# A change to a kernel

A Trainium2 kernel in Tile for eight cores. Each change is traced through the code before it is run; then its result is given, and at the end why.

## The inputs

From the reference program:

~~~python
D_MODEL = 2048
BATCH = 1
SEQ = 256
DEPTH = 1
DA_HEADS = 8
DA_HEAD_DIM = 64
DA_V_DIM = 2 * DA_HEAD_DIM
DA_QK_WIDTH = DA_HEADS * 2 * DA_HEAD_DIM
DA_V_WIDTH = DA_HEADS * DA_V_DIM
ROPE_THETA = 500000.0
ROPE_DIM = DA_HEAD_DIM // 4
Q_BLOCK = 128
RW_HEADS = 16
RW_HEAD_DIM = 64
RW_WIDTH = RW_HEADS * RW_HEAD_DIM
DECAY_LORA = 64
AAA_LORA = 64
GATE_LORA = 160
GN_EPS = 64e-5
N_BRANCH = 2
N_EXPERTS = 16
EXPERT_FF = 1024
CAPACITY_FACTOR = 2
RMS_EPS = 1e-6
DA_COLS = 2 * DA_QK_WIDTH + DA_V_WIDTH
RW_COLS = 3 * RW_WIDTH + 2 * DECAY_LORA + 2 * AAA_LORA + GATE_LORA
GATE_COLS = N_BRANCH * D_MODEL
IN_COLS = DA_COLS + RW_COLS + GATE_COLS
RW_SPLITS = tuple(int(v) for v in np.cumsum(
    [RW_WIDTH, RW_WIDTH, RW_WIDTH, DECAY_LORA, DECAY_LORA, AAA_LORA, AAA_LORA]))
kernel_name = "hybrid_diffattn_rwkv7_ecmoe_encoder"
~~~

## The kernel

This version passes the check below. Parts that the changes do not touch are left out, as marked.

~~~python
import numpy as np
import ml_dtypes
from concourse import mybir
import concourse.bass as bass
AF = mybir.ActivationFunctionType
OP = mybir.AluOpType
AX = ("core_a", "core_b", "hbm")
BF = mybir.dt.bfloat16
F32 = mybir.dt.float32
XA = mybir.AxisListType.X
ALL = [list(range(8))]
CDEC = float(np.exp(-0.5))
def input_shard_spec():
# ... lines 14 to 16 left out
    spec["r_k"] = (None, AX, None)
    for n in ("w2_f", "w2_b", "a2_f", "a2_b", "g2", "w_branch_a", "w_branch_b", "w_out"):
        spec[n] = col
    spec["w_router"] = (None, AX, None)
# ... lines 21 to 23 left out
def _consts():
    i = np.arange(128)
    eye = np.eye(128)
    blk = (i[:, None] // 64 == i[None] // 64).astype(np.float64)
    up = (i[:, None] < i[None]).astype(np.float64)
    lo = up.T
    mr = np.zeros((2, 2, 128, 128))
    mr[0, 0], mr[0, 1] = up, up + eye
    mr[1, 0], mr[1, 1] = lo, lo + eye
    ml = np.zeros((7, 2, 128, 128))
    for l in range(7):
        b = 1 << l
        same = (i[:, None] // (2 * b) == i[None] // (2 * b)) & (i[:, None] // b != i[None] // b)
# ... lines 37 to 43 stand in the diff
    ang = t[:, None].astype(np.float32) * inv[None]
    cs = np.stack([np.cos(ang), np.sin(ang)], 1).reshape(2, 128, 16).transpose(1, 0, 2).reshape(128, 32)
    iota = np.tile(np.arange(1, 33)[None], (128, 1))
    slot = (i % 32 + 1)[:, None]
    cf = np.concatenate([eye, blk / 64.0, cs, iota, slot], axis=1).astype(np.float32)
    rep = np.zeros((16, 8, 128))
    for r in range(8):
        for q in range(128):
            rep[2 * r + (q // 32) % 2, r, q] = 1
    rep = rep.reshape(16, 1024).astype(ml_dtypes.bfloat16)
    return cb, cf, rep, np.eye(16).astype(ml_dtypes.bfloat16)
def kernel(tc, ins, outs):
    nc = tc.nc
    pid = nc.sync.partition_id()
    cb_np, cf_np, rep_np, e16_np = _consts()
    cb_d, cf_d, rep_d, e16_d = (nc.inline_tensor(a, name=n) for a, n in ((cb_np, "cbt"), (cf_np, "cft"), (rep_np, "rept"), (e16_np, "e16t")))
    x, out = ins["x"][0], outs[0][0]
    wi = ins["w_in"][0]
    ld = nc.sync.dma_start
    ld2 = nc.sync.dma_start
    V, S, G, PE = nc.vector, nc.scalar, nc.gpsimd, nc.tensor
    ctx = []
    def pool(name, bufs, psum=False):
        p = tc.psum_pool(name=name, bufs=bufs) if psum else tc.sbuf_pool(name=name, bufs=bufs, reuse_waits="tile")
        ctx.append(p)
# ... lines 69 to 78 stand in the diff
        return cur[0].tile([p] + list(shape), dt, name=name or f"t{cnt[0]}")
    def TR(shape, dt, tag, bufs, p=128):
        cnt[0] += 1
        return cur[0].tile([p] + list(shape), dt, name=f"r{cnt[0]}", tag=tag, bufs=bufs)
    def BIG(shape, dt=BF):
        cnt[0] += 1
        return res.tile([128] + list(shape), dt, name=f"b{cnt[0]}", tag="big", bufs=4)
# ... lines 86 to 136 stand in the diff
    for q in range(4):
        want(("lo", q), [4, 416], wi[:, 6144:6560].rearrange("(p k) f -> p k f", k=16)[:, 4 * q:4 * q + 4, :])
    for n in (1, 0, 2):
        want_w(("rw", n), 3072 + 1024 * n, 128)
    for n in range(3):
        want_w(("da", n), 1024 * n, 128)
    for n in range(2):
        src = wi[:, bass.ds(pid * 256 + 6560 + 2048 * n, 256)].rearrange("(p k) f -> p k f", k=16)
        for half in range(2):
            want(("g", 2 * n + half), [8, 256], src[:, 8 * half:8 * half + 8, :])
    for n, nm in enumerate(("w_branch_a", "w_branch_b")):
        want(("br", n), [8, 256], ins[nm][0].rearrange("(k p) f -> p k f", p=128))
    for half in range(2):
        want(("wo", half), [8, 256], ins["w_out"][0].rearrange("(k p) f -> p k f", p=128)[:, 8 * half:8 * half + 8, :])
    srcs = {}
    for e in range(2):
        srcs[("g", e)] = ins["w_gate_e"][0, e].rearrange("(p k) f -> p k f", k=16)
        srcs[("u", e)] = ins["w_up_e"][0, e].rearrange("(p k) f -> p k f", k=16)
    for kk in range(8):
        for m in "gu":
            for e in range(2):
                want((m, e, kk), [2, 1024], srcs[(m, e)][:, 2 * kk:2 * kk + 2, :])
    for p_ in range(2):
# ... lines 160 to 198 stand in the diff
    V.tensor_scalar(out=omu[:], in0=vc[:], scalar1=-1.0, scalar2=1.0, op0=OP.mult, op1=OP.add)
    mu2 = T([2], F32, "mu2", p=32)
    V.tensor_scalar(out=mu2[:, 0:1], in0=mug2[:], scalar1=0.5, scalar2=None, op0=OP.mult)
    V.tensor_scalar(out=mu2[:, 1:2], in0=mug2[:], scalar1=-1.0, scalar2=1.0, op0=OP.mult, op1=OP.add)
    eps_rms = T([1], F32, "eps_rms")
    V.memset(eps_rms[:], 1e-6)
    eps_gn = T([1], F32, "eps_gn")
# ... lines 206 to 212 stand in the diff
    def rsqrt_cols(dst, src, n, scale, eps):
        t = T([n], F32)
# ... lines 215 to 233 stand in the diff
            mm(ps[:], wf(k)[:, c0:c0 + width], xT[:, k, :], k == 0, k == 15)
# ... lines 235 to 249 stand in the diff
    proj_mix(lambda k: wt["rw", 2][:, k, :], 0, 128, hmu[:, 11:12], omu[:, 11:12], pv[:])
    twd = T([256], BF, "twd")
    S.activation(out=twd[:], in_=wdm[:], func=AF.Tanh)
    wap = [PS([2, 256]) for d in range(2)]
    for d in range(2):
        mm(wap[d][:, 1, :], a2s[64 * d:64 * d + 64, :], adm[64 * d:64 * d + 64, :])
    for d in range(2):
        mm(wap[d][:, 0, :], w2s[64 * d:64 * d + 64, :], twd[64 * d:64 * d + 64, :])
    sw = TR([2, 256], F32, "x2", 10)
    ag = TR([2, 256], F32, "x2", 10)
# ... lines 260 to 267 stand in the diff
    S.activation(out=gds2[:], in_=gdm2[:], func=AF.Sigmoid)
    ggp = PS([256])
    mm(ggp[:], g2a[:], gds[:], True, False)
# ... lines 271 to 289 stand in the diff
    Lv = Ls[:].rearrange("p d (c t) -> p d c t", c=2)
    Lc = TR([2, 2, 128], F32, "x2", 10)
    Ec = TR([2, 2, 128], F32, "x2", 10)
    V.tensor_tensor(out=Lc[:], in0=Lv, in1=Lv[:, :, :, 63:64].to_broadcast([128, 2, 2, 128]), op=OP.subtract)
    V.tensor_tensor(out=Ec[:], in0=Lc[:], in1=sw[:].rearrange("p d (c t) -> p d c t", c=2), op=OP.subtract)
    fs = T([2], F32, "fs")
    V.tensor_tensor(out=fs[:], in0=Ls[:, :, 191], in1=Ls[:, :, 63], op=OP.subtract)
    S.activation(out=fs[:], in_=fs[:], func=AF.Exp, scale=-CDEC)
    e1, e2, e3 = (TR([2, 256], F32, "x2", 10) for n in range(3))
    fl = lambda t, d: t[:, d, :, :].rearrange("p c t -> p (c t)")
    for d, (sa, sr, sb) in enumerate((((Ec, -1), (Lc, -1), (Lc, 1)), ((Lc, 1), (Ec, 1), (Ec, -1)))):
        for dst, (src, sg) in ((e1, sa), (e2, sr), (e3, sb)):
            S.activation(out=dst[:, d, :], in_=fl(src, d), func=AF.Exp, scale=sg * CDEC)
    b2 = lambda t: t[:, None, :].to_broadcast([128, 2, 256])
    AR = T([2, 2, 2, 128], BF, "AR")
    bt, kt = T([2, 256], BF, "bt"), T([2, 256], BF, "kt")
    kd, tb = TR([2, 256], F32, "x2", 10), TR([2, 256], F32, "x2", 10)
    oka = T([1], F32, "oka")
    V.tensor_scalar(out=oka[:], in0=ck_a, scalar1=-1.0, scalar2=1.0, op0=OP.mult, op1=OP.add)
    V.tensor_scalar(out=kd[:], in0=ag[:], scalar1=ck_a, scalar2=oka[:], op0=OP.mult, op1=OP.add)
    V.tensor_tensor(out=kd[:], in0=kd[:], in1=b2(pk), op=OP.mult)
    c2 = lambda t: t.rearrange("p (c t) -> p c t", c=2)
# ... lines 312 to 319 stand in the diff
    V.scalar_tensor_tensor(out=bon[:], in0=ksum[:], scalar=crk, in1=pr[:], op0=OP.mult, op1=OP.mult)
    bps = PS([256])
    mm(bps[:], blkb, bon[:])
    bv = T([256], F32, "bv")
    V.tensor_tensor(out=bv[:], in0=bps[:], in1=pv[:], op=OP.mult)
    pvb = T([256], BF, "pvb")
    S.activation(out=pvb[:], in_=pv[:], func=AF.Copy)
    vtp = PS([2, 128], BF)
    for c in range(2):
        PE.transpose(vtp[:, c, :], pvb[:, 128 * c:128 * c + 128], ident)
    vt = T([2, 128], BF, "vt")
    V.tensor_copy(out=vt[:], in_=vtp[:])
    bkp = PS([2, 2, 128], BF)
    for d in range(2):
        PE.transpose(bkp[:, d, 0, :], bt[:, d, 128 * d:128 * d + 128], ident)
# ... lines 335 to 428 stand in the diff
    S.activation(out=y[:], in_=yps[:], func=AF.Copy)
    mps = PS([256])
    mm(mps[:], blk64, y[:])
    yc, ysq = TR([256], F32, "x1", 5), TR([256], F32, "x1", 5)
    V.tensor_tensor(out=yc[:], in0=y[:], in1=mps[:], op=OP.subtract)
    S.activation(out=ysq[:], in_=yc[:], func=AF.Square)
# ... lines 435 to 442 stand in the diff
    yb = T([256], BF, "yb")
    V.tensor_tensor(out=yb[:], in0=yc[:], in1=gg[:], op=OP.mult)
    def allgather(dst, src, pat, name):
        with tc.collective(replica_groups=ALL, shared_outs=[dst], sems=1, stream=name) as cc:
# ... lines 447 to 463 stand in the diff
    V.tensor_reduce(out=qss[:], in_=qsq[:], axis=XA, op=OP.add)
    nh8 = T([8], F32, "nh8")
    V.memset(nh8[:], -0.5)
    qrs = T([8], F32, "qrs")
    V.tensor_scalar(out=qrs[:], in0=qss[:], scalar1=1.0 / 64, scalar2=1e-6, op0=OP.mult, op1=OP.add)
    G.tensor_tensor(out=qrs[:], in0=qrs[:], in1=nh8[:], op=OP.pow)
    V.tensor_tensor(out=qk8, in0=qk8, in1=qrs[:, :, None].to_broadcast([128, 8, 64]), op=OP.mult)
    qn = T([2, 4, 64], BF, "qn")
    for tt in range(2):
        V.tensor_tensor(out=qk[:, tt].rearrange("p (a b) c -> p a b c", a=2), in0=qk[:, tt].rearrange("p (a b) c -> p a b c", a=2),
                        in1=bcv[:, 0:2, None, :].to_broadcast([128, 2, 2, 64]), op=OP.mult)
    V.tensor_copy(out=qn[:].rearrange("p a b c -> p (a b) c"), in_=qk8)
    cosb = cs[:, :, None, 0:8].to_broadcast([128, 2, 4, 8])
    sinb = cs[:, :, None, 8:16].to_broadcast([128, 2, 4, 8])
    x1, x2 = qk[:, :, :, 0:8], qk[:, :, :, 8:16]
    ra, rb, rc, rd = (T([2, 4, 8], F32) for _ in range(4))
    G.tensor_tensor(out=ra[:], in0=x1, in1=cosb, op=OP.mult)
    G.tensor_tensor(out=rb[:], in0=x2, in1=sinb, op=OP.mult)
    G.tensor_tensor(out=rc[:], in0=x2, in1=cosb, op=OP.mult)
# ... lines 483 to 489 stand in the diff
    qT = T([2, 256], BF, "qT")
    V.tensor_copy(out=qT[:], in_=qtp[:].rearrange("p a b c -> p a (b c)"))
    lam = T([4], F32, "lam")
    lpr = T([2, 64], F32, "lpr")
    V.tensor_tensor(out=lpr[:], in0=bcv[:, 2:6, :].rearrange("p (a b) c -> p a b c", b=2)[:, :, 0, :], in1=bcv[:, 2:6, :].rearrange("p (a b) c -> p a b c", b=2)[:, :, 1, :], op=OP.mult)
    V.tensor_reduce(out=lam[:, 0:2], in_=lpr[:], axis=XA, op=OP.add)
    S.activation(out=lam[:, 0:2], in_=lam[:, 0:2], func=AF.Exp)
    V.tensor_tensor(out=lam[:, 2:3], in0=lam[:, 1:2], in1=lam[:, 0:1], op=OP.subtract)
# ... lines 498 to 504 stand in the diff
        mx = T([2], F32)
# ... lines 506 to 512 stand in the diff
        V.reciprocal(out=sm[:], in_=sm[:])
        V.tensor_tensor(out=sm[:, 1:2], in0=sm[:, 1:2], in1=lam[:, 3:4], op=OP.mult)
# ... lines 515 to 526 stand in the diff
    osq = T([2, 128], F32, "osq")
    G.tensor_tensor(out=osq[:], in0=oa[:], in1=oa[:], op=OP.mult)
    oss = T([2], F32, "oss")
    V.tensor_reduce(out=oss[:], in_=osq[:], axis=XA, op=OP.add)
    ors = T([2], F32, "ors")
# ... lines 532 to 558 stand in the diff
        for j in range(2):
            ps = PS([256])
            for r_ in range(8):
                mm(ps[:], wt["br", n][:, r_, 128 * j:128 * j + 128], src[:, r_, :], r_ == 0, r_ == 7)
            V.tensor_tensor(out=md[:, j, :], in0=ps[:], in1=gt[:, n, j, :], op=OP.mult)
    V.tensor_tensor(out=mg[:], in0=m1[:], in1=m2[:], op=OP.add)
    pump(2)
    mall = BIG([8, 2, 256])
    allgather(mall[:], mg[:], "R p a f -> S p R a f", "mg")
    h32 = T([2, 256], F32, "h32")
    hb = T([2, 256], BF, "hb")
    pl = T([2, 17], F32, "pl")
    hj = T([256], F32, "hj")
    for tt in range(2):
        ps = PS([256])
        for kk in range(16):
            mm(ps[:], mall[:, kk // 2, kk % 2, 128 * tt:128 * tt + 128], wt["wo", kk // 8][:, kk % 8, :], kk == 0, kk == 15)
# ... lines 576 to 582 stand in the diff
    V.tensor_copy(out=fcol[:], in_=fps[:])
    wrg = T([2, 16], F32, "wrg")
    V.tensor_tensor(out=wrg[:], in0=wr[:], in1=fcol[:, :, None].to_broadcast([128, 2, 16]), op=OP.mult)
    hT = T([2, 256], F32, "hT")
    htp = PS([2, 256])
    for tt in range(2):
        for j in range(2):
            PE.transpose(htp[:, j, 128 * tt:128 * tt + 128], h32[:, tt, 128 * j:128 * j + 128], identf)
    S.activation(out=hT[:], in_=htp[:], func=AF.Copy)
    lps = PS([2, 16])
    for tt in range(2):
        for j in range(2):
            mm(lps[:, tt, :], hT[:, j, 128 * tt:128 * tt + 128], wrg[:, j, :], j == 0, j == 1)
    V.tensor_copy(out=pl[:, :, 0:16], in_=lps[:])
    hall = BIG([2, 8, 256])
# ... lines 598 to 603 stand in the diff
    rs = T([2], F32, "rs")
    rsqrt_cols(rs[:], lg[:, :, 16], 2, 1.0 / 2048, 1e-6)
    lgt = T([2, 16], F32, "lgt")
    V.tensor_tensor(out=lgt[:], in0=lg[:, :, 0:16], in1=rs[:, :, None].to_broadcast([128, 2, 16]), op=OP.mult)
    lmx = T([2], F32, "lmx")
    V.tensor_reduce(out=lmx[:], in_=lgt[:], axis=XA, op=OP.max)
    V.tensor_tensor(out=lgt[:], in0=lgt[:], in1=lmx[:, :, None].to_broadcast([128, 2, 16]), op=OP.subtract)
    S.activation(out=lgt[:], in_=lgt[:], func=AF.Exp)
    lsm = T([2], F32, "lsm")
    V.tensor_reduce(out=lsm[:], in_=lgt[:], axis=XA, op=OP.add)
    V.reciprocal(out=lsm[:], in_=lsm[:])
    V.tensor_tensor(out=lgt[:], in0=lgt[:], in1=lsm[:, :, None].to_broadcast([128, 2, 16]), op=OP.mult)
    afp = PS([256], p=16)
    for tt in range(2):
# ... lines 618 to 624 stand in the diff
        V.max(out=m8[:], in_=prv[:])
        V.match_replace(out=wk[i][:], in_to_replace=m8[:], in_values=prv[:], imm_value=-1.0)
        prv = wk[i]
    selm = T([256], F32, "selm", p=16)
    V.tensor_scalar(out=selm[:], in0=prv[:], scalar1=0.0, scalar2=None, op0=OP.is_lt)
    pos = T([256], F32, "pos", p=16)
    V.tensor_tensor_scan(out=pos[:], data0=onesb[0:16, :], data1=selm[:], initial=0.0, op0=OP.mult, op1=OP.add)
    posm = T([256], BF, "posm", p=16)
    V.tensor_tensor(out=posm[:], in0=pos[:], in1=selm[:], op=OP.mult)
    pmp = PS([2, 2])
    for tt in range(2):
        mm(pmp[:, tt, :], posm[:, 128 * tt:128 * tt + 128], esel[:])
    pm = T([2, 2], F32, "pm")
    V.tensor_copy(out=pm[:], in_=pmp[:])
    oh = T([4, 32], F32, "oh")
    V.tensor_tensor(out=oh[:], in0=iota32[:, None, :].to_broadcast([128, 4, 32]), in1=pm[:].rearrange("p a b -> p (a b)")[:, :, None].to_broadcast([128, 4, 32]), op=OP.is_equal)
    oh4 = oh[:].rearrange("p (a b) c -> p a (b c)", a=2)
    sel = T([2, 64], BF, "sel")
    V.tensor_tensor(out=sel[:], in0=oh4, in1=rs[:, :, None].to_broadcast([128, 2, 64]), op=OP.mult)
    xe = T([16, 64], BF, "xe")
    for q in range(2):
        ps = PS([8, 64])
        for kq in range(8):
            k = 8 * q + kq
            for tt in range(2):
# ... lines 650 to 656 stand in the diff
            for m, ps in (("g", pg), ("u", pu)):
                for fh in range(2):
                    for e in range(2):
                        j = 2 * fh + e
                        mm(ps[32 * j:32 * j + 32, :], xe[:, k, 32 * e:32 * e + 32], wt[m, e, kk][:, k2, 512 * fh:512 * fh + 512], k == 0, k == 15, tile_position=(0, 32 * j))
        pump(4)
    affb = T([256], BF, "affb", p=16)
    V.tensor_copy(out=affb[:], in_=aff[:])
    C = T([8, 256], BF, "C")
    for r_ in range(8):
        pcs = PS([2, 256])
        mm(pcs[:, 0, :], rep[:, r_, :], posm[:])
        mm(pcs[:, 1, :], rep[:, r_, :], affb[:])
        ab = TR([256], BF, "ab", 2)
        S.activation(out=ab[:], in_=pcs[:, 1, :], func=AF.Copy)
        V.scalar_tensor_tensor(out=C[:, r_, :], in0=pcs[:, 0, :], scalar=slotc, in1=ab[:], op0=OP.is_equal, op1=OP.mult)
    sg = T([512], F32, "sg")
    S.activation(out=sg[:], in_=pg[:], func=AF.Silu)
    hid = T([512], BF, "hid")
    V.tensor_tensor(out=hid[:], in0=sg[:], in1=pu[:], op=OP.mult)
    hdp = PS([4, 128], BF)
    for c in range(4):
        PE.transpose(hdp[:, c, :], hid[:, 128 * c:128 * c + 128], ident)
# ... lines 680 to 686 stand in the diff
                for e in range(2):
                    j = 2 * dh + e
                    mm(yp[32 * j:32 * j + 32, :], hdT[:, c, 64 * fh + 32 * e:64 * fh + 32 * e + 32], wt["d", p_, e, kt_ // 2][:, kt_ % 2, 512 * dh:512 * dh + 512], kt_ == 0, kt_ == 7, tile_position=(0, 32 * j))
        pump(8)
        ye = T([512], BF, f"ye{p_}")
        S.activation(out=ye[:], in_=yp[:], func=AF.Copy)
        yeall = BIG([8, 512])
        allgather(yeall[:], ye[:], "R p f -> S p R f", f"ye{p_}")
        for tt in range(2):
            ot = TR([1024], BF, "ot", 2)
            for dh in range(2):
                ps = PS([512])
                rr = slice(64 * dh, 64 * dh + 64)
                for r_ in range(8):
                    mm(ps[:], C[rr, r_, 128 * tt:128 * tt + 128], yeall[rr, r_, :], r_ == 0, r_ == 7)
                c0 = 1024 * p_ + 512 * dh
                V.tensor_tensor(out=ot[:, 512 * dh:512 * dh + 512], in0=ps[:], in1=hall[:, tt].rearrange("p r f -> p (r f)")[:, c0:c0 + 512], op=OP.add)
            ld(out=out[128 * tt:128 * tt + 128, 1024 * p_:1024 * p_ + 1024], in_=ot[:])
    for p in reversed(ctx):
        p.__exit__(None, None, None)
~~~

## The check

Each version is built for the chip and then run in the instruction-level simulator with its race detector on. The run must end, and the outputs must be finite and agree with the reference within bounds. A version can fail by a data race, a semaphore race, a deadlock, NaN or inf, wrong values, a read of memory that it has not written, or a refusal by the build. The simulator fills memory that was never written with NaN and refuses most reads of bytes that still belong to an earlier tile. Tile gives a tile its slot at its first write; tiles of one tag take their slots in the order in which the code first writes them, while other ready work may be reordered; a deadlock over slots is found when the kernel is built. The race detector takes semaphore waits and drains, with what follows from them, as order. Queue order serves between TensorE's matmuls and transposes, except in the row-tile case below; on another engine it does not order a compute instruction's write after an earlier compute instruction's read, whatever the distance. It also counts as data races, when nothing orders them, two engines on one PSUM bank and 32-partition quadrant, reads included; two matmuls from different row tiles of one tiling mode into one bank and quadrant; and two Pool instructions in which different Q7 cores both read or both write the same 16 partitions, the cores being counted from each operand's start partition. A wait on an engine's compute instruction covers its earlier compute instructions. Most reads of SBUF or PSUM bytes last written under another tensor's name are refused, padding included.

## Change 1, to the kernel above

~~~diff
--- before.py
+++ after.py
@@ -37,7 +37,8 @@
         ml[l, 0] = same * lo
         ml[l, 1] = same * up
     m0t = np.stack([ml[0, 0].T, ml[0, 1].T])
-    parts = [eye, blk] + [mr[d, k] for d in range(2) for k in range(2)] + [ml[l, d] for l in range(7) for d in range(2)] + [m0t[0], m0t[1]]
+    pk = lambda l, d: ml[l, d].reshape(128, 64 >> l, 2, 1 << l)[:, :, d, :].reshape(128, 64)
+    parts = [eye, blk] + [mr[d, k] for d in range(2) for k in range(2)] + [m0t[0], m0t[1]] + [pk(l, d) for l in range(1, 7) for d in range(2)]
     cb = np.concatenate(parts, axis=1).astype(ml_dtypes.bfloat16)
     t = np.arange(256)
     inv = (500000.0 ** (-(np.arange(0, 16, 2, dtype=np.float32) / 16))).astype(np.float32)
@@ -69,10 +70,10 @@
         return p.__enter__()
     res = pool("res", 1)
     cur = [res]
-    NSLOT = 20
+    NSLOT, NSLOT2 = 19, 12
     wp = pool("wp", NSLOT)
     pp = pool("pp", 6, True)
-    pa = pool("pa", 2, True)
+    pf = pool("pf", 2, True)
     cnt = [0]
     def T(shape, dt=F32, name=None, p=128):
         cnt[0] += 1
@@ -86,51 +87,57 @@
     def PS(shape, dt=F32, p=128):
         cnt[0] += 1
         return pp.tile([p] + list(shape), dt, name=f"ps{cnt[0]}", tag="ps")
-    def PA(shape, dt=F32, p=128):
+    def PF(shape, dt=F32, p=128):
         cnt[0] += 1
-        return pa.tile([p] + list(shape), dt, name=f"pa{cnt[0]}", tag="pa")
-    def W(shape):
+        return pf.tile([p] + list(shape), dt, name=f"pf{cnt[0]}", tag="pf")
+    def W(shape, p=None):
         cnt[0] += 1
-        return wp.tile([128] + list(shape), BF, name=f"w{cnt[0]}", tag="w")
+        return (p or wp).tile([128] + list(shape), BF, name=f"w{cnt[0]}", tag="w")
     def mm(o, l, r, start=True, stop=True, **kw):
         return PE.matmul(o, l, r, start=start, stop=stop, skip_group_check=True, **kw)
     xs = BIG([2, 2048])
     for tt in range(2):
         ld(out=xs[:, tt, :], in_=x[128 * tt:128 * tt + 128, :])
-    cb = T([22, 128], BF, "cb")
+    cb = T([1792], BF, "cb")
+    ld(out=cb[:, 0:256], in_=cb_d[:, 0:256])
+    ident, blkb = cb[:, 0:128], cb[:, 128:256]
+    lds, ldg = nc.scalar.dma_start, nc.gpsimd.dma_start
+    gn = T([2, 16], BF, "gn")
+    lds(out=gn[:, 0, :], in_=ins["attn_norm_g"][0].rearrange("(p k) -> p k", k=16))
     cf = T([321], F32, "cf")
-    ld2(out=cf[:], in_=cf_d[:, :])
-    ld2(out=cb[:], in_=cb_d[:, :].rearrange("p (a b) -> p a b", b=128))
-    ident, blkb = cb[:, 0, :], cb[:, 1, :]
+    lds(out=cf[:], in_=cf_d[:, :])
     identf, blk64 = cf[:, 0:128], cf[:, 128:256]
     cs = cf[:, 256:288].rearrange("p (a b) -> p a b", a=2)
     iota32, slotc = cf[:, 288:320], cf[:, 320:321]
-    gn = T([2, 16], BF, "gn")
-    ld2(out=gn[:, 0, :], in_=ins["attn_norm_g"][0].rearrange("(p k) -> p k", k=16))
-    ld2(out=gn[:, 1, :], in_=ins["ffn_norm_g"][0].rearrange("(p k) -> p k", k=16))
     NV = 16
     vrow = T([128], BF, "vrow", p=NV)
+    mu = ins["shift_mu"]
+    w2s, a2s = T([128], BF, "w2s"), T([128], BF, "a2s")
     for n, nm in enumerate(("w0_f", "w0_b", "a0_f", "a0_b", "k_k", "k_a", "ln_x_w", "ln_x_b")):
-        ld2(out=vrow[n:n + 1, :], in_=ins[nm][:, :])
-    ld2(out=vrow[8:9, :], in_=ins["r_k"].rearrange("a h c -> a (h c)"))
-    mu = ins["shift_mu"]
-    for n in range(3):
-        ld2(out=vrow[9 + n:10 + n, :], in_=mu[:, bass.ds(pid * 128 + 1024 * n, 128)])
-    ld2(out=vrow[12:13, :], in_=mu[:, 3072:3200])
-    ld2(out=vrow[13:14, :], in_=mu[:, 3200:3328])
-    ld2(out=vrow[14:15, :], in_=mu[:, 3328:3456])
-    ld2(out=vrow[15:16, :], in_=ins["subln_g"][:, :])
+        (lds if n < 4 else ldg)(out=vrow[n:n + 1, :], in_=ins[nm][:, :])
+    ldg(out=vrow[8:9, :], in_=ins["r_k"].rearrange("a h c -> a (h c)"))
+    ldg(out=vrow[12:15, :], in_=mu[0, 3072:3456].rearrange("(n c) -> n c", n=3))
+    ldg(out=vrow[15:16, :], in_=ins["subln_g"][:, :])
     mug2 = T([1], BF, "mug2", p=32)
-    ld2(out=mug2[:], in_=mu[0, 3456:3488].rearrange("(p o) -> p o", o=1))
+    ldg(out=mug2[:], in_=mu[0, 3456:3488].rearrange("(p o) -> p o", o=1))
+    for t, a, b in ((w2s, "w2_f", "w2_b"), (a2s, "a2_f", "a2_b")):
+        lds(out=t[0:64, :], in_=ins[a][0])
+        lds(out=t[64:128, :], in_=ins[b][0])
+    ld(out=vrow[9:12, :], in_=mu[0, 0:3072].rearrange("(n c) -> n c", n=3)[:, bass.ds(pid * 128, 128)])
+    g2a, g2b = T([128], BF, "g2a"), T([128], BF, "g2b", p=32)
     todo = []
     wt = {}
     def want(key, shape, src):
         todo.append((key, shape, src))
-    def pump(n):
+    hist = []
+    def pump(n, p=None):
         for _ in range(min(n, len(todo))):
             key, shape, src = todo.pop(0)
-            t = W(shape)
-            ld(out=t[:], in_=src)
+            t = W(shape, p)
+            i = ld(out=t[:], in_=src)
+            hist.append(i)
+            if len(hist) > 3:
+                tc.add_manual_dep(i.ins, hist[-4].ins.name, mybir.DependencyInfo(mybir.DependencyClass.Sync, mybir.DependencyReason.DATA), reason="few loads in flight")
             wt[key] = t
     def want_w(key, c0, width):
         want(key, [16, width], wi[:, bass.ds(pid * width + c0, width)].rearrange("(p k) f -> p k f", k=16))
@@ -160,39 +167,41 @@
         for kk in range(4):
             for e in range(2):
                 want(("d", p_, e, kk), [2, 1024], ins["w_down_e"][0, e].rearrange("(k p) d -> p k d", p=128)[:, 2 * kk:2 * kk + 2, 1024 * p_:1024 * p_ + 1024])
-    pump(NSLOT)
-    w2s, a2s = T([128], BF, "w2s"), T([128], BF, "a2s")
-    for t, a, b in ((w2s, "w2_f", "w2_b"), (a2s, "a2_f", "a2_b")):
-        ld2(out=t[0:64, :], in_=ins[a][0])
-        ld2(out=t[64:128, :], in_=ins[b][0])
-    g2a, g2b = T([128], BF, "g2a"), T([128], BF, "g2b", p=32)
-    ld2(out=g2a[:], in_=ins["g2"][0, 0:128, :])
-    ld2(out=g2b[:], in_=ins["g2"][0, 128:160, :])
+    pump(4)
+    ldg(out=g2a[:], in_=ins["g2"][0, 0:128, :])
+    ldg(out=g2b[:], in_=ins["g2"][0, 128:160, :])
+    pump(3)
+    ld(out=cb[:, 256:], in_=cb_d[:, 256:])
+    pump(3)
     bcv = T([6, 64], BF, "bcv")
     for n, nm in enumerate(("q_norm_g", "k_norm_g", "lambda_q1", "lambda_k1", "lambda_q2", "lambda_k2")):
-        ld2(out=bcv[:, n, :], in_=ins[nm][:, :].to_broadcast([128, 64]))
+        ldg(out=bcv[:, n, :], in_=ins[nm][:, :].to_broadcast([128, 64]))
+    pump(NSLOT - 10)
+    ldg(out=gn[:, 1, :], in_=ins["ffn_norm_g"][0].rearrange("(p k) -> p k", k=16))
     xsl = T([2, 256], BF, "xsl")
-    ld2(out=xsl[:], in_=x[:, bass.ds(pid * 256, 256)].rearrange("(a p) f -> p a f", p=128))
+    ld(out=xsl[:], in_=x[:, bass.ds(pid * 256, 256)].rearrange("(a p) f -> p a f", p=128))
     wr = T([2, 16], BF, "wr")
-    ld2(out=wr[:], in_=ins["w_router"][0].rearrange("(j p) e -> p j e", p=128))
+    ldg(out=wr[:], in_=ins["w_router"][0].rearrange("(j p) e -> p j e", p=128))
     frow = T([128], BF, "frow", p=2)
-    ld2(out=frow[:], in_=ins["ffn_norm_g"][0, bass.ds(pid * 256, 256)].rearrange("(j p) -> j p", p=128))
+    ld(out=frow[:], in_=ins["ffn_norm_g"][0, bass.ds(pid * 256, 256)].rearrange("(j p) -> j p", p=128))
     rep = T([8, 128], BF, "rep", p=16)
-    ld2(out=rep[:], in_=rep_d[:, :].rearrange("p (a b) -> p a b", b=128))
+    ldg(out=rep[:], in_=rep_d[:, :].rearrange("p (a b) -> p a b", b=128))
     esel = T([2], BF, "esel", p=16)
-    ld2(out=esel[:], in_=e16_d[:, bass.ds(pid * 2, 2)])
+    ld(out=esel[:], in_=e16_d[:, bass.ds(pid * 2, 2)])
     neghalf = T([4], F32, "neghalf")
     V.memset(neghalf[:], -0.5)
     onesb = T([256], BF, "onesb")
     V.memset(onesb[:], 1.0)
     ngf = T([2, 16], F32, "ngf")
-    V.tensor_copy(out=ngf[:], in_=gn[:])
-    vps = PS([NV], BF)
+    V.tensor_copy(out=ngf[:, 0, :], in_=gn[:, 0, :])
+    vps = PF([NV], BF)
     PE.transpose(vps[:], vrow[:], ident[0:NV, 0:NV])
     vc = T([NV], F32, "vc")
     V.tensor_copy(out=vc[:], in_=vps[:])
     W0, A0 = 0, 2
     ck_k, ck_a, clnw, clnb, crk = (vc[:, n:n + 1] for n in (4, 5, 6, 7, 8))
+    nck = T([1], F32, "nck")
+    V.tensor_scalar(out=nck[:], in0=ck_k, scalar1=-1.0, scalar2=None, op0=OP.mult)
     hmu = T([NV], F32, "hmu")
     omu = T([NV], F32, "omu")
     V.tensor_scalar(out=hmu[:], in0=vc[:], scalar1=0.5, scalar2=None, op0=OP.mult)
@@ -206,7 +215,17 @@
     V.memset(eps_gn[:], 64e-5)
     early = tc.sbuf_pool(name="early", bufs=1)
     cur[0] = early.__enter__()
-    ss = T([2], F32, "ss")
+    ZT = {}
+    xT = BIG([16, 256])
+    for k in range(16):
+        ps = PS([256], BF)
+        for tt in range(2):
+            PE.transpose(ps[:, 128 * tt:128 * tt + 128], xs[:, tt, :].rearrange("t (p k) -> t k p", k=16)[:, k, :], ident)
+        if k % 2:
+            S.activation(out=xT[:, k, :], in_=ps[:], func=AF.Copy, scale=ngf[:, 0, k:k + 1])
+        else:
+            V.tensor_scalar(out=xT[:, k, :], in0=ps[:], scalar1=ngf[:, 0, k:k + 1], scalar2=None, op0=OP.mult)
+    ss = T([4], F32, "ss")
     junk, junk2 = BIG([2048]), BIG([2048])
     S.activation(out=junk[:], in_=xs[:, 0, :], func=AF.Square, accum_out=ss[:, 0:1])
     V.scalar_tensor_tensor(out=junk2[:], in0=xs[:, 1, :], scalar=1.0, in1=xs[:, 1, :], op0=OP.mult, op1=OP.mult, accum_out=ss[:, 1:2])
@@ -215,19 +234,12 @@
         V.tensor_scalar(out=t[:], in0=src, scalar1=scale, scalar2=eps, op0=OP.mult, op1=OP.add)
         G.tensor_tensor(out=dst, in0=t[:], in1=neghalf[:, 0:n], op=OP.pow)
     rstd = T([2], F32, "rstd")
-    xn = BIG([2, 2048])
-    for tt in range(2):
-        rsqrt_cols(rstd[:, tt:tt + 1], ss[:, tt:tt + 1], 1, 1.0 / 2048, 1e-6)
-        V.tensor_scalar(out=xn[:, tt, :], in0=xs[:, tt, :], scalar1=rstd[:, tt:tt + 1], scalar2=None, op0=OP.mult)
-    xT = BIG([16, 256])
-    for k in range(16):
-        ps = PS([256], BF)
-        for tt in range(2):
-            PE.transpose(ps[:, 128 * tt:128 * tt + 128], xn[:, tt, :].rearrange("t (p k) -> t k p", k=16)[:, k, :], ident)
-        if k % 2:
-            S.activation(out=xT[:, k, :], in_=ps[:], func=AF.Copy, scale=ngf[:, 0, k:k + 1])
-        else:
-            V.tensor_scalar(out=xT[:, k, :], in0=ps[:], scalar1=ngf[:, 0, k:k + 1], scalar2=None, op0=OP.mult)
+    rsqrt_cols(rstd[:], ss[:, 0:2], 2, 1.0 / 2048, 1e-6)
+    rbp = PF([2, 128])
+    for tt in range(2):
+        mm(rbp[:, tt, :], rstd[:, tt:tt + 1].to_broadcast([128, 128]), identf)
+    rstdB = T([256], F32, "rstdB")
+    V.tensor_copy(out=rstdB[:], in_=rbp[:].rearrange("p a b -> p (a b)"))
     def proj_mix(wf, c0, width, hm, om, dst, dt=F32, func=None):
         ps = PS([256], p=width)
         for k in range(16):
@@ -235,15 +247,17 @@
         pad = TR([258], F32, "pad", 3, p=width)
         V.memset(pad[:, 0:1], 0.0)
         V.memset(pad[:, 257:258], 0.0)
-        S.activation(out=pad[:, 1:257], in_=ps[:], func=AF.Copy)
+        V.tensor_tensor(out=pad[:, 1:257], in0=ps[:], in1=rstdB[0:width, :], op=OP.mult)
         sh = TR([256], F32, "sh", 2, p=width)
         V.tensor_tensor(out=sh[:], in0=pad[:, 0:256], in1=pad[:, 2:258], op=OP.add)
         u = TR([256], F32, "u", 2, p=width)
-        S.activation(out=u[:], in_=ps[:], func=AF.Copy, scale=om)
+        S.activation(out=u[:], in_=pad[:, 1:257], func=AF.Copy, scale=om)
         V.scalar_tensor_tensor(out=dst, in0=sh[:], scalar=hm, in1=u[:], op0=OP.mult, op1=OP.add)
     wdm, adm, gdm, gdm2 = TR([256], F32, "x1", 5), T([256], BF, "adm"), TR([256], F32, "x1", 5), TR([256], F32, "x1", 5, p=32)
     proj_mix(lambda k: wt["lo", k // 4][:, k % 4, :], 0, 128, hmu[:, 12:13], omu[:, 12:13], wdm[:])
     proj_mix(lambda k: wt["lo", k // 4][:, k % 4, :], 128, 128, hmu[:, 13:14], omu[:, 13:14], adm[:])
+    proj_mix(lambda k: wt["lo", k // 4][:, k % 4, :], 256, 128, hmu[:, 14:15], omu[:, 14:15], gdm[:])
+    proj_mix(lambda k: wt["lo", k // 4][:, k % 4, :], 384, 32, mu2[:, 0:1], mu2[:, 1:2], gdm2[:])
     pr, pk, pv = T([256], F32, "pr"), T([256], F32, "pk"), T([256], F32, "pv")
     proj_mix(lambda k: wt["rw", 1][:, k, :], 0, 128, hmu[:, 10:11], omu[:, 10:11], pk[:])
     proj_mix(lambda k: wt["rw", 0][:, k, :], 0, 128, hmu[:, 9:10], omu[:, 9:10], pr[:])
@@ -260,8 +274,6 @@
     for d in range(2):
         S.activation(out=sw[:, d, :], in_=wap[d][:, 0, :], func=AF.Sigmoid, bias=vc[:, W0 + d:W0 + d + 1])
         S.activation(out=ag[:, d, :], in_=wap[d][:, 1, :], func=AF.Sigmoid, bias=vc[:, A0 + d:A0 + d + 1])
-    proj_mix(lambda k: wt["lo", k // 4][:, k % 4, :], 256, 128, hmu[:, 14:15], omu[:, 14:15], gdm[:])
-    proj_mix(lambda k: wt["lo", k // 4][:, k % 4, :], 384, 32, mu2[:, 0:1], mu2[:, 1:2], gdm2[:])
     pump(7)
     gds, gds2 = T([256], BF, "gds"), T([256], BF, "gds2", p=32)
     S.activation(out=gds[:], in_=gdm[:], func=AF.Sigmoid)
@@ -271,19 +283,17 @@
     mm(ggp[:], g2b[:], gds2[:], False, True)
     gg = T([256], F32, "gg")
     S.activation(out=gg[:], in_=ggp[:], func=AF.Copy)
-    kkr = TR([256], F32, "x1", 5)
-    V.tensor_scalar(out=kkr[:], in0=pk[:], scalar1=ck_k, scalar2=None, op0=OP.mult)
     ksq = T([256], BF, "ksq")
-    S.activation(out=ksq[:], in_=kkr[:], func=AF.Square)
+    S.activation(out=ksq[:], in_=pk[:], func=AF.Square, scale=ck_k)
     nps = PS([256])
     mm(nps[:], blkb, ksq[:])
-    nrm = TR([256], F32, "x1", 5)
-    S.activation(out=nrm[:], in_=nps[:], func=AF.Sqrt)
-    V.tensor_scalar(out=nrm[:], in0=nrm[:], scalar1=1e-12, scalar2=None, op0=OP.max)
     rn = TR([256], F32, "x1", 5)
-    V.reciprocal(out=rn[:], in_=nrm[:])
-    kkn = T([256], F32, "kkn")
-    V.scalar_tensor_tensor(out=kkn[:], in0=kkr[:], scalar=-1.0, in1=rn[:], op0=OP.mult, op1=OP.mult)
+    V.tensor_scalar(out=rn[:], in0=nps[:], scalar1=1e-24, scalar2=None, op0=OP.max)
+    S.activation(out=rn[:], in_=rn[:], func=AF.Ln)
+    S.activation(out=rn[:], in_=rn[:], func=AF.Exp, scale=-0.5)
+    kkn, kkp = T([256], F32, "kkn"), T([256], F32, "kkp")
+    V.scalar_tensor_tensor(out=kkn[:], in0=pk[:], scalar=nck[:], in1=rn[:], op0=OP.mult, op1=OP.mult)
+    S.activation(out=kkp[:], in_=kkn[:], func=AF.Copy, scale=-1.0)
     Ls = TR([2, 256], F32, "x2", 10)
     for d in range(2):
         V.tensor_tensor_scan(out=Ls[:, d, :], data0=onesb[:], data1=sw[:, d, :], initial=0.0, op0=OP.mult, op1=OP.add)
@@ -312,8 +322,8 @@
     for d in range(2):
         V.tensor_tensor(out=AR[:, d, :, 0, :], in0=c2(kkn[:]), in1=c2(e1[:, d, :]), op=OP.mult)
         V.tensor_tensor(out=AR[:, d, :, 1, :], in0=c2(pr[:]), in1=c2(e2[:, d, :]), op=OP.mult)
-    V.scalar_tensor_tensor(out=tb[:], in0=ag[:], scalar=-1.0, in1=e3[:], op0=OP.mult, op1=OP.mult)
-    V.tensor_tensor(out=bt[:], in0=tb[:], in1=b2(kkn), op=OP.mult)
+    G.tensor_tensor(out=tb[:], in0=ag[:], in1=b2(kkp), op=OP.mult)
+    V.tensor_tensor(out=bt[:], in0=tb[:], in1=e3[:], op=OP.mult)
     V.tensor_tensor(out=kt[:], in0=kd[:], in1=e3[:], op=OP.mult)
     ksum, bon = TR([256], F32, "x1", 5), T([256], BF, "bon")
     G.tensor_tensor(out=ksum[:], in0=kd[:, 0, :], in1=kd[:, 1, :], op=OP.add)
@@ -335,94 +345,102 @@
         PE.transpose(bkp[:, d, 1, :], kt[:, d, 128 * d:128 * d + 128], ident)
     bktok = T([2, 2, 128], BF, "bktok")
     V.tensor_copy(out=bktok[:], in_=bkp[:])
-    mrv = cb[:, 2:6, :].rearrange("p (d k) t -> p d k t", d=2)
-    mlv = cb[:, 6:20, :].rearrange("p (l d) t -> p l d t", d=2)
-    m0t = cb[:, 20:22, :]
-    AT = {}
-    Z, M, MT = {}, {}, {}
-    HD = [(d, h) for d in range(2) for h in range(2)]
-    for g in range(2):
-        zp = [PS([2, 128]) for h in range(2)]
-        for n, (d, h) in enumerate(HD):
+    mrv = cb[:, 256:768].rearrange("p (d k t) -> p d k t", d=2, k=2)
+    m0t = cb[:, 768:1024].rearrange("p (d t) -> p d t", d=2)
+    mlv = cb[:, 1024:1792].rearrange("p (l d t) -> p l d t", l=6, d=2)
+    ATb, ATk, M, MT = {}, {}, {}, {}
+    def amat(dst, src, d, h):
+        r = slice(64 * h, 64 * h + 64)
+        ps = PS([2, 2, 128])
+        for g in range(2):
             c = d ^ g
-            r, ts = slice(64 * h, 64 * h + 64), slice(128 * c, 128 * c + 128)
-            ps = PS([2, 2, 128])
-            mm(ps[:, 0], bt[r, d, ts], AR[r, d, c, :, :])
-            mm(ps[:, 1], kt[r, d, ts], AR[r, d, c, :, :])
-            mm(zp[h][:, d, :], AR[r, d, c, 0, :], bt[r, d, ts])
-            at = T([2, 2, 128], BF, f"at{g}{n}")
-            V.tensor_tensor(out=at[:], in0=ps[:], in1=mrv[:, d, None, :, :].to_broadcast([128, 2, 2, 128]), op=OP.mult)
-            AT[g, n] = at
-        z = TR([4, 128], BF, "z", 3)
-        bc4 = lambda m: m[:, :, None, :].to_broadcast([128, 2, 2, 128])
-        q4 = lambda t: t.rearrange("p (d h) t -> p d h t", d=2)
+            mm(ps[:, g], src[r, d, 128 * c:128 * c + 128], AR[r, d, c, :, :])
+        at = T([2, 2, 128], BF)
+        V.tensor_tensor(out=at[:], in0=ps[:], in1=mrv[:, d, None, :, :].to_broadcast([128, 2, 2, 128]), op=OP.mult)
+        dst[d, h] = at
+    for d in range(2):
+        MT[d], M[d] = T([4, 128], BF, f"MT{d}"), T([4, 128], BF, f"M{d}")
         for h in range(2):
-            V.tensor_tensor(out=q4(z[:])[:, :, h, :], in0=zp[h][:], in1=mlv[:, 0], op=OP.mult)
-        m = TR([4, 128], BF, "m", 4)
-        G.tensor_tensor(out=m[:], in0=z[:], in1=ident[:, None, :].to_broadcast([128, 4, 128]), op=OP.add)
-        mt = TR([4, 128], BF, "mt", 4)
-        for n, (d, h) in enumerate(HD):
-            G.tensor_tensor(out=mt[:, n, :], in0=AT[g, n][:, 0, 0, :], in1=m0t[:, d, :], op=OP.mult)
-        G.tensor_tensor(out=mt[:], in0=mt[:], in1=ident[:, None, :].to_broadcast([128, 4, 128]), op=OP.add)
-        M[g], MT[g] = m, mt
+            amat(ATb, bt, d, h)
+            o = MT[d][:, 2 * h:2 * h + 2, :]
+            V.tensor_tensor(out=o, in0=ATb[d, h][:, :, 0, :], in1=m0t[:, d, None, :].to_broadcast([128, 2, 128]), op=OP.mult)
+            V.tensor_tensor(out=o, in0=o, in1=ident[:, None, :].to_broadcast([128, 2, 128]), op=OP.add)
+        ps = PS([4, 128], BF)
+        for n in range(4):
+            PE.transpose(ps[:, n, :], MT[d][:, n, :], ident)
+        S.activation(out=M[d][:], in_=ps[:], func=AF.Copy)
+    def halves(t, l, k):
+        return t.rearrange("p n (q two b) -> p n q two b", two=2, b=1 << l)[:, :, :, k, :]
+    p4 = lambda t, l: t.rearrange("p n (q b) -> p n q b", b=1 << l)
     for l in range(1, 7):
-        for g in range(2):
-            zp = PS([4, 128])
+        zp = {}
+        for d in range(2):
+            ZT[l, d] = TR([4, 128], BF, f"z{d}", 2)
+            G.memset(ZT[l, d][:], 0.0)
+        for d in range(2):
+            zp[d] = PS([4, 64])
+            mh = halves(M[d][:], l, d)
             for n in range(4):
-                mm(zp[:, n, :], AT[g, n][:, 0, 0, :], M[g][:, n, :])
-            z = TR([4, 128], BF, "z", 3)
-            V.tensor_tensor(out=q4(z[:]), in0=q4(zp[:]), in1=bc4(mlv[:, l]), op=OP.mult)
-            tp = PS([4, 128])
+                mm(zp[d][:, n, :], ATb[d, n // 2][:, n % 2, 0, :], mh[:, n])
+            V.tensor_tensor(out=halves(ZT[l, d][:], l, d), in0=p4(zp[d][:], l), in1=p4(mlv[:, l - 1, d, None, :].to_broadcast([128, 4, 64]), l), op=OP.mult)
+        for d in range(2):
+            zh = halves(ZT[l, d][:], l, d)
+            mh = halves(M[d][:], l, d)
+            th = halves(MT[d][:], l, 1 - d)
+            if l < 6:
+                mp = PS([4, 64])
+                for n in range(4):
+                    mm(mp[:, n, :], MT[d][:, n, :], zh[:, n])
+                V.tensor_tensor(out=mh, in0=p4(mp[:], l), in1=mh, op=OP.add)
+            tp = PS([4, 64])
             for n in range(4):
-                mm(tp[:, n, :], z[:, n, :], MT[g][:, n, :], True, False)
-                mm(tp[:, n, :], ident, MT[g][:, n, :], False, True)
-            if l < 6:
-                mp = PS([4, 128])
-                for n in range(4):
-                    mm(mp[:, n, :], MT[g][:, n, :], z[:, n, :])
-                m = TR([4, 128], BF, "m", 4)
-                V.tensor_tensor(out=m[:], in0=mp[:], in1=M[g][:], op=OP.add)
-                M[g] = m
-            mt = TR([4, 128], BF, "mt", 4)
-            S.activation(out=mt[:], in_=tp[:], func=AF.Copy)
-            MT[g] = mt
+                mm(tp[:, n, :], ZT[l, d][:, n, :], th[:, n], True, False)
+                mm(tp[:, n, :], ident, th[:, n], False, True)
+            S.activation(out=th, in_=p4(tp[:], l), func=AF.Copy)
+        if l == 1:
+            for d in range(2):
+                for h in range(2):
+                    amat(ATk, kt, d, h)
     U = {}
     Sst = None
     for g in range(2):
         wps = [PS([2, 64]) for h in range(2)]
-        for n, (d, h) in enumerate(HD):
-            c = d ^ g
+        wsb = T([2, 2, 64], BF)
+        for h in range(2):
             r = slice(64 * h, 64 * h + 64)
-            mm(wps[h][:, d, :], AT[g, n][:, 1, 0, :], vt[:, c, r], True, g == 0)
-            if g == 1:
-                mm(wps[h][:, d, :], AR[r, d, c, 0, :], Sst[r, d, :], False, True)
-        wsb = T([4, 64], BF)
-        V.tensor_copy(out=q4(wsb[:])[:, :, 0, :], in_=wps[0][:])
-        S.activation(out=q4(wsb[:])[:, :, 1, :], in_=wps[1][:], func=AF.Copy)
-        ups = PS([4, 64])
-        for n in range(4):
-            mm(ups[:, n, :], MT[g][:, n, :], wsb[:, n, :])
-        u = T([4, 64], BF)
+            for d in range(2):
+                mm(wps[h][:, d, :], ATk[d, h][:, g, 0, :], vt[:, d ^ g, r], True, g == 0)
+                if g == 1:
+                    mm(wps[h][:, d, :], AR[r, d, d ^ g, 0, :], Sst[r, d, :], False, True)
+            if h == 0:
+                V.tensor_copy(out=wsb[:, h], in_=wps[h][:])
+            else:
+                S.activation(out=wsb[:, h], in_=wps[h][:], func=AF.Copy)
+        ups = PS([2, 2, 64])
+        for h in range(2):
+            for d in range(2):
+                mm(ups[:, h, d, :], MT[d][:, 2 * h + g, :], wsb[:, h, d, :])
+        u = T([2, 2, 64], BF)
         V.tensor_copy(out=u[:], in_=ups[:])
         U[g] = u
         if g == 0:
             sp = PS([2, 64])
-            for n, (d, h) in enumerate(HD):
+            for h in range(2):
                 r = slice(64 * h, 64 * h + 64)
-                mm(sp[r, d, :], bktok[:, d, 0, r], u[:, n, :], True, False)
-                mm(sp[r, d, :], bktok[:, d, 1, r], vt[:, d, r], False, True)
+                for d in range(2):
+                    mm(sp[r, d, :], bktok[:, d, 0, r], u[:, h, d, :], True, False)
+                    mm(sp[r, d, :], bktok[:, d, 1, r], vt[:, d, r], False, True)
             Sst = T([2, 64], BF, "Sst")
             V.tensor_tensor(out=Sst[:], in0=sp[:], in1=fs[:, :, None].to_broadcast([128, 2, 64]), op=OP.mult)
-    yps = PA([256])
+    yps = PS([256])
     for h in range(2):
         r = slice(64 * h, 64 * h + 64)
         for c in range(2):
             o = yps[r, 128 * c:128 * c + 128]
             for d in range(2):
-                g, n = d ^ c, 2 * d + h
-                at = AT[g, n]
-                mm(o, U[g][:, n, :], at[:, 0, 1, :], d == 0, False)
-                mm(o, vt[:, c, r], at[:, 1, 1, :], False, d == 1 and g == 0)
+                g = d ^ c
+                mm(o, U[g][:, h, d, :], ATb[d, h][:, g, 1, :], d == 0, False)
+                mm(o, vt[:, c, r], ATk[d, h][:, g, 1, :], False, d == 1 and g == 0)
                 if g == 1:
                     mm(o, Sst[r, d, :], AR[r, d, c, 1, :], False, d == 1)
     y = TR([256], F32, "x1", 5)
@@ -435,8 +453,8 @@
     vps2 = PS([256])
     mm(vps2[:], blk64, ysq[:])
     sd = TR([256], F32, "x1", 5)
-    S.activation(out=sd[:], in_=vps2[:], func=AF.Sqrt, bias=eps_gn[:])
-    V.reciprocal(out=sd[:], in_=sd[:])
+    S.activation(out=sd[:], in_=vps2[:], func=AF.Ln, bias=eps_gn[:])
+    S.activation(out=sd[:], in_=sd[:], func=AF.Exp, scale=-0.5)
     V.tensor_tensor(out=yc[:], in0=yc[:], in1=sd[:], op=OP.mult)
     V.tensor_scalar(out=yc[:], in0=yc[:], scalar1=clnw, scalar2=clnb, op0=OP.mult, op1=OP.add)
     V.tensor_tensor(out=yc[:], in0=yc[:], in1=bv[:], op=OP.add)
@@ -447,17 +465,17 @@
             (recv,) = cc.sems
             inc = cc.remote_dma_broadcast_einops(dst, src, remote_sem=recv, repeat=pat)
             cc.wait_inc(recv, inc, acquire=[dst])
-    qk = TR([2, 4, 64], F32, "x2", 10)
+    qk = TR([2, 4, 64], F32, "a2", 4)
     va = T([2, 128], BF, "va")
     for tt in range(2):
-        ps = PS([3, 128])
+        ps = PF([3, 128])
         for n in range(3):
             for k in range(16):
                 mm(ps[:, n, :], xT[:, k, 128 * tt:128 * tt + 128], wt["da", n][:, k, :], k == 0, k == 15)
-        V.tensor_copy(out=qk[:, tt].rearrange("p a b -> p (a b)"), in_=ps[:, 0:2, :].rearrange("p a b -> p (a b)"))
-        S.activation(out=va[:, tt, :], in_=ps[:, 2, :], func=AF.Copy)
+        V.tensor_scalar(out=qk[:, tt].rearrange("p a b -> p (a b)"), in0=ps[:, 0:2, :].rearrange("p a b -> p (a b)"), scalar1=rstd[:, tt:tt + 1], scalar2=None, op0=OP.mult)
+        S.activation(out=va[:, tt, :], in_=ps[:, 2, :], func=AF.Copy, scale=rstd[:, tt:tt + 1])
     pump(3)
-    qsq = TR([8, 64], F32, "x2", 10)
+    qsq = TR([8, 64], F32, "a2", 4)
     qk8 = qk[:].rearrange("p a b c -> p (a b) c")
     G.tensor_tensor(out=qsq[:], in0=qk8, in1=qk8, op=OP.mult)
     qss = T([8], F32, "qss")
@@ -483,7 +501,7 @@
     G.tensor_tensor(out=rd[:], in0=x1, in1=sinb, op=OP.mult)
     V.tensor_tensor(out=qn[:, :, :, 0:8], in0=ra[:], in1=rb[:], op=OP.subtract)
     V.tensor_tensor(out=qn[:, :, :, 8:16], in0=rc[:], in1=rd[:], op=OP.add)
-    qtp = PS([2, 2, 128], BF)
+    qtp = PF([2, 2, 128], BF)
     for tt in range(2):
         for n in range(2):
             PE.transpose(qtp[:, n, tt, :], qn[:, tt, 2 * n:2 * n + 2, :].rearrange("p a b -> p (a b)"), ident)
@@ -498,7 +516,7 @@
     V.tensor_scalar(out=lam[:, 3:4], in0=lam[:, 2:3], scalar1=-0.2, scalar2=None, op0=OP.add)
     oa = T([2, 128], F32, "oa")
     for tt in range(2):
-        sp = [PS([256]) for s in range(2)]
+        sp = [PF([256]) for s in range(2)]
         for s in range(2):
             r = slice(64 * s, 64 * s + 64)
             mm(sp[s][:], qT[r, 0, 128 * tt:128 * tt + 128], qT[r, 1, :])
@@ -506,7 +524,7 @@
         for s in range(2):
             V.tensor_reduce(out=mx[:, s:s + 1], in_=sp[s][:], axis=XA, op=OP.max)
         V.tensor_scalar(out=mx[:], in0=mx[:], scalar1=-0.125, scalar2=None, op0=OP.mult)
-        es = TR([2, 256], F32, "x2", 10)
+        es = TR([2, 256], F32, "a2", 4)
         sm = T([2], F32)
         for s in range(2):
             S.activation(out=es[:, s, :], in_=sp[s][:], func=AF.Exp, bias=mx[:, s:s + 1], scale=0.125, accum_out=sm[:, s:s + 1])
@@ -515,12 +533,12 @@
         V.tensor_scalar(out=es[:, 1, :], in0=es[:, 1, :], scalar1=sm[:, 1:2], scalar2=None, op0=OP.mult)
         aa = T([256], BF)
         V.scalar_tensor_tensor(out=aa[:], in0=es[:, 0, :], scalar=sm[:, 0:1], in1=es[:, 1, :], op0=OP.mult, op1=OP.add)
-        atp = PS([2, 128], BF)
+        atp = PF([2, 128], BF)
         for kt_ in range(2):
             PE.transpose(atp[:, kt_, :], aa[:, 128 * kt_:128 * kt_ + 128], ident)
         aT = T([2, 128], BF)
         S.activation(out=aT[:], in_=atp[:], func=AF.Copy)
-        op_ = PS([128])
+        op_ = PF([128])
         for kt_ in range(2):
             mm(op_[:], aT[:, kt_, :], va[:, kt_, :], kt_ == 0, kt_ == 1)
         V.tensor_copy(out=oa[:, tt, :], in_=op_[:])
@@ -532,27 +550,32 @@
     rsqrt_cols(ors[:], oss[:], 2, 1.0 / 128, 1e-6)
     on = T([2, 128], BF, "on")
     V.tensor_tensor(out=on[:], in0=oa[:], in1=ors[:, :, None].to_broadcast([128, 2, 128]), op=OP.mult)
-    otp = PS([2, 128], BF)
+    otp = PF([2, 128], BF)
     for tt in range(2):
         PE.transpose(otp[:, tt, :], on[:, tt, :], ident)
     ya = T([256], BF, "ya")
     sg8 = T([1], F32, "sg8")
     V.tensor_scalar(out=sg8[:], in0=vc[:, 15:16], scalar1=0.8, scalar2=None, op0=OP.mult)
     S.activation(out=ya[:], in_=otp[:].rearrange("p a b -> p (a b)"), func=AF.Copy, scale=sg8[:])
+    graw = res.tile([128, 2, 2, 256], BF, name="graw")
+    for n in range(2):
+        for j in range(2):
+            ps = PF([256])
+            for k in range(16):
+                mm(ps[:], wt["g", 2 * n + k // 8][:, k % 8, 128 * j:128 * j + 128], xT[:, k, :], k == 0, k == 15)
+            V.tensor_tensor(out=graw[:, n, j, :], in0=ps[:], in1=rstdB[:], op=OP.mult)
+    pump(4)
     yall = BIG([2, 8, 256])
     yaall, yball = yall[:, 0], yall[:, 1]
     allgather(yaall, ya[:], "R p f -> S p R f", "ya")
     allgather(yball, yb[:], "R p f -> S p R f", "yb")
     early.__exit__(None, None, None)
+    wp2 = pool("wp2", NSLOT2)
     cur[0] = pool("late", 1)
-    gt = T([2, 2, 256], BF, "gt")
-    for n in range(2):
-        for j in range(2):
-            ps = PS([256])
-            for k in range(16):
-                mm(ps[:], wt["g", 2 * n + k // 8][:, k % 8, 128 * j:128 * j + 128], xT[:, k, :], k == 0, k == 15)
-            S.activation(out=gt[:, n, j, :], in_=ps[:], func=AF.Sigmoid)
-    pump(4)
+    pump(NSLOT2, wp2)
+    V.tensor_copy(out=ngf[:, 1, :], in_=gn[:, 1, :])
+    gt = graw
+    S.activation(out=gt[:], in_=graw[:], func=AF.Sigmoid)
     mg = T([2, 256], BF, "mg")
     m1, m2 = T([2, 256], F32, "m1"), T([2, 256], F32, "m2")
     for n, (src, md) in enumerate(((yaall, m1), (yball, m2))):
@@ -576,7 +599,6 @@
         V.tensor_tensor(out=h32[:, tt, :], in0=ps[:], in1=xsl[:, tt, :], op=OP.add)
         S.activation(out=hj[:], in_=h32[:, tt, :], func=AF.Square, accum_out=pl[:, tt, 16:17])
     pump(2)
-    V.tensor_copy(out=hb[:], in_=h32[:])
     fps = PS([2], BF)
     PE.transpose(fps[:], frow[:], ident[0:2, 0:2])
     fcol = T([2], F32, "fcol")
@@ -598,6 +620,7 @@
     plall = T([8, 34], F32, "plall")
     plf = pl[:].rearrange("p a b -> p (a b)")
     allgather(plall[:], plf, "R p f -> S p R f", "pl")
+    V.tensor_copy(out=hb[:], in_=h32[:])
     allgather(hall[:], hb[:], "R p a f -> S p a R f", "hb")
     lg = T([2, 17], F32, "lg")
     V.tensor_reduce(out=lg[:].rearrange("p a b -> p (a b)"), in_=plall[:].rearrange("p r f -> p f r"), axis=XA, op=OP.add)
@@ -618,7 +641,7 @@
         PE.transpose(afp[:, 128 * tt:128 * tt + 128], lgt[:, tt, :], identf)
     aff = T([256], F32, "aff", p=16)
     V.tensor_copy(out=aff[:], in_=afp[:])
-    wk = [T([256], F32, f"wk{i}", p=16) for i in range(4)]
+    wk = [T([256], F32, f"wk{i}", p=16) for i in range(2)] * 2
     prv = aff
     for i in range(4):
         m8 = T([8], F32, p=16)
@@ -650,7 +673,7 @@
                 lhs = hall[:, tt].rearrange("p r f -> p (r f)").rearrange("t (p k) -> t k p", k=16)[:, k, :]
                 mm(ps[:, kq, :], lhs, sel[:, tt, :], tt == 0, tt == 1)
         V.tensor_tensor(out=xe[:, 8 * q:8 * q + 8, :], in0=ps[:], in1=ngf[:, 1, 8 * q:8 * q + 8, None].to_broadcast([128, 8, 64]), op=OP.mult)
-    pg, pu = PA([512]), PA([512])
+    pg, pu = PF([512]), PF([512])
     for kk in range(8):
         for k2 in range(2):
             k = 2 * kk + k2
@@ -680,7 +703,7 @@
     hdT = T([4, 128], BF, "hdT")
     V.tensor_copy(out=hdT[:], in_=hdp[:])
     for p_ in range(2):
-        yp = PA([512])
+        yp = PF([512])
         for kt_ in range(8):
             fh, c = kt_ // 4, kt_ % 4
             for dh in range(2):
~~~

### Trace

1. The hunks, in order.
- Constants: `cb` is repacked into 256 + 512 + 256 + 12·64 = 1792 columns.
- Pools: `wp` goes from 20 to 19 slots, `NSLOT2` = 12 is new, and `pa` becomes `pf` (2 banks).
- Loads: spread over SP, ACT and Pool. `pump` gains a pool argument and a dependency on the load three back.
- RMS norm: `xT` takes raw `xs`, and `rstd` is applied later through `rstdB`, in `proj_mix`, `qk`, `va` and `graw`.
- `kkn`, `kkp` and `sd` use Ln and Exp. `tb` moves to Pool.
- Doubling: regrouped by direction, in-place `M`/`MT`, half-width products, zeroed `z0`/`z1`.
- Attention moves to PF and tag `a2`. Gates go to `graw`. `wp2` opens after `early`. `hb` and `wk` change.

2. Constants. Does the packed mask select the right columns? `ml[l, d].reshape(128, 64 >> l, 2, 1 << l)[:, :, d, :]` keeps half d of each pair of blocks. For d=0 the mask is `same * lo`: row in the second half, column in the first, so half 0 holds every nonzero column. For d=1 it is half 1. Views 256:768, 768:1024 and 1024:1792 match the order of `parts`, and l−1 indexes levels 1 to 6.

3. Doubling algebra. With b = 2^l, the old update was z = mask(A·M), M += M·z, MT += zᵀ·MT. M is block diagonal at width b; the mask keeps z's columns in half d, so M·z changes only those columns; `mh` is half d. In MT the change sits in columns of half 1−d; `th = halves(MT[d][:], l, 1 - d)`. The stationary `ZT[l, d][:, n, :]` is read in full, so its other half must be defined: `G.memset(ZT[l, d][:], 0.0)` precedes the VectorE write of half d. At l=1 there are 32 blocks of 2 columns per matrix, at l=3 8 of 8, at l=6 1 of 64, always 64 columns. At l=6 `mp` is skipped; M is not read afterwards.

4. Is MT overwritten before `mp` reads it? `mp` and `tp` are both written before `S.activation(out=th, ...)`, and Tile tracks the WAR on `MT[d]`. Index n = 2h+g agrees in `ATb[d, n // 2][:, n % 2]`, in `MT[d][:, 2 * h + g, :]` and in `U[g][:, h, d, :]`. The level-0 base is MT = I + masked Aᵀ, and M is its transpose. `ATk` is made at l=1, before `wps` and `yps` use it.

5. Operand shapes. `zp[d][:, n, :]` is [128, 64] while the moving operand is [128, q, b], 64 elements in the same order. Is that legal? Counts agree and each access fits one start plus step/count pairs. The printed lines show no shape check in the builder, so this stays a small risk. Strided VectorE and ScalarE operands have three free dims, of which n and q merge (q·2b = 128).

6. PSUM. 6 + 2 = 8 banks. Apart from `amat` at l=1, the level loop holds zp0, zp1, mp, tp, mp, tp: six at most. PF: `sp` takes both banks, and `atp` waits for the `es` reads. `pg` and `pu` take both, and `yp` waits for `sg`/`hid`, which need nothing from `yp`. Each `amat` bank receives one row tile (r fixed by h). In `tp` the start/stop pairs run one column block at a time, so a later start clears only bits of finished columns, as the Trainium skill's PSUM page describes. `sp` and `yps` keep the same sequential form.

7. Deferred norm. `rbp[m, n] = Σ_k rstd[k]·I[k, n] = rstd[n]`, so `rstdB` is a per-token row on every partition. `pad` takes it before the shift, so neighbours carry their own token's scale, and `u` now reads `pad`. `qk` and `va` have tokens on partitions and use the rstd column. `graw` is scaled before Sigmoid. Every xT consumer is covered. VectorE takes one PSUM input in each case.

8. Norms. max(nps, 1e-24), then exp(−0.5·ln) gives at most 1e12, the old limit. `tb` = ag·kkp, times e3, equals (−ag·e3)·kkn. The input of `sd` is at least eps. Pool touches only SBUF there, all from partition 0.

9. Loads. All accesses using `pid` (`vrow[9:12]`, `xsl`, `frow`, `esel`, weights) remain on `ld`, the queue that owns the register. `vrow` rows: 0–3 ACT, 4–8 Pool, 9–11 SP, 12–15 Pool; all 16 are written before the transpose. `gn[:, 1]` is loaded before the late `ngf[:, 1]` copy.

10. Weight slots. There are 18 + 32 + 16 = 66 loads. The first 19 come from 4+3+3+9. pump(7) reuses four `lo` and three `rw`, all read by then (the gate projections moved ahead), making 26; then 29, 33, and 45 with `wp2`, then 47 and 49. The expert loop gives 53, 57, 61. At kk=3 only three of the four tiles freed are in `wp` (the fourth, `("u",1,3)`, is in `wp2`). Does load 65 deadlock? It needs `("u",1,6)`, released at kk=6; load 66 needs a kk=7 tile. Matmuls of kk=4 to 7 need loads up to 50, issued earlier, and other ready work may pass. The added dependency points backwards in load order. No cycle follows.

11. SBUF in bytes. `res`: BIG 32768, `cb` 3584, `cf` 1312, `graw` 2048 and small ones, about 46272. `wp`: 19·4096 = 77824. `early`: `x2` 20480, `a2` 8192, `x1` 5120, pad/sh/u 7264, `ATb`/`ATk` 8192, M/MT 4096, z 4096 and the rest, about 87424. Total about 211520 against about 208 KiB. It fits by roughly 1.3 KiB, with small tiles rounded to 32 bytes. Late: 49152 plus about 37 KiB is below `early`.

12. Reuse. BIG: xs, xT, junk, junk2, then `yall` in a released slot; xT's last read is `graw`, before the exit. `graw` is in `res`, so it survives. `rstdB` and `rstd` have no reads after the exit. `wk` alternates two tiles; each step reads the other one, and the last result is `wk[1]`. `hb` is still written before its allgather.

13. Weighing. No order, slot or value fault follows from the printed lines. The riskiest new access is the full read of `ZT[l, d]`, closed by the `G.memset`. Remaining doubts are the thin SBUF margin and the builder's acceptance of the [128, 64] against [128, q, b] matmul. The forecast is a pass.

Verdict before the run: it passes the check (chance of passing: 72 in 100).

### Result

The version passed the check.

## Why change 1 passed

A near version deadlocked:

~~~text
concourse.bass_interp.DeadlockException: Deadlock detected!
Core 0, ins I-1335, BassTilePoolBoundary (release boundary of pool early) from kernel.py::572 deadlocked waiting for instruction I-1368, InstActivation from kernel.py::578 to complete in instruction I-1335
Core 0, ins I-1335, BassTilePoolBoundary (release boundary of pool early) from kernel.py::572 deadlocked waiting for instruction I-2273, BassTileRelease from test.py::544 to start in instruction I-1335
[cut]
~~~

From that version to this one:

~~~diff
--- before.py
+++ after.py
@@ -558,5 +558,5 @@
     V.tensor_scalar(out=sg8[:], in0=vc[:, 15:16], scalar1=0.8, scalar2=None, op0=OP.mult)
     S.activation(out=ya[:], in_=otp[:].rearrange("p a b -> p (a b)"), func=AF.Copy, scale=sg8[:])
-    graw = T([2, 2, 256], BF, "graw")
+    graw = res.tile([128, 2, 2, 256], BF, name="graw")
     for n in range(2):
         for j in range(2):
@@ -575,5 +575,5 @@
     pump(NSLOT2, wp2)
     V.tensor_copy(out=ngf[:, 1, :], in_=gn[:, 1, :])
-    gt = T([2, 2, 256], BF, "gt")
+    gt = graw
     S.activation(out=gt[:], in_=graw[:], func=AF.Sigmoid)
     mg = T([2, 256], BF, "mg")
~~~

The easiest place to break was the closing of pool `early`. `early.__exit__(None, None, None)` puts a release boundary that waits for every tile of that pool to be released, and the late pools open behind it. The gate products are computed before that line, but their Sigmoid, `S.activation(out=gt[:], in_=graw[:], func=AF.Sigmoid)`, is written after it, into the late region. In the near version `graw = T([2, 2, 256], BF, "graw")` drew from `cur[0]`, then `early`, and `gt` was a tile of `late`. The boundary therefore needed `graw` released, its release needed the Sigmoid, and the Sigmoid stands behind the boundary and writes memory that the boundary hands over.

The message says this: I-1335, the release boundary of pool early, waits for I-1368, an InstActivation, and for I-2273, a BassTileRelease. By the line numbers of the hunks, kernel.py::572 is `early.__exit__(None, None, None)` and kernel.py::578 is the Sigmoid, so I-1368 is the Sigmoid. That I-2273 is the release of `graw` is likely; the printed text does not name the tiles.

Here `graw = res.tile([128, 2, 2, 256], BF, name="graw")` and `gt = graw` keep the tile in `res`, which closes only at the end, so the boundary no longer depends on a later read. The deciding rule comes from the message and the code: a pool's boundary waits for all users of its tiles.

On a chip. No chip run of this version is shown, and a pass in the simulator leaves that open.

The trace in hindsight. The forecast was right. Step 12 decided it: "`graw` is in `res`, so it survives" names the protecting line, though it speaks of survival and not of the boundary's wait for later users. Step 13 named the full read of `ZT[l, d]` as riskiest instead. Step 1 is false where it sends `qk` and `va` through `rstdB`: they take the `rstd` column, as step 7 says.

Step 10 is right at "Matmuls of kk=4 to 7 need loads up to 50, issued earlier": the 18 loads before the experts plus 32 gate and up loads make 50. Of these, 49 are issued before the expert loop, and `("u", 1, 7)`, load 50, comes from pump(4) after kk=0, which is earlier than load 65 after kk=3. Its slot reasoning otherwise leans on reordering.

Step 11's totals lump many tiles as "the rest" without listing them. The pass settles the space doubt and the builder's acceptance of the [128, 64] against [128, q, b] matmul.

To carry over. When work is moved ahead of a pool's exit while its consumer stays behind and writes memory that the exit hands over, check that the tile between them belongs to a pool that outlives the exit; otherwise the release boundary waits for an instruction that stands behind it.
